# A change to a kernel

A Trainium2 kernel in raw Bass. Each change is traced through the code before it is run; then its result is given, and at the end why.

## The inputs

From the reference program:

~~~python
D_MODEL = 1024
BATCH = 1
SEQ = 512
DEPTH = 2
GRID_W = 64
CTX_LEN = 256
HEAD_DIM = 64
FOURIER_GROUPS = 4
FOURIER_GROUP_DIM = 64
FOURIER_WIDTH = FOURIER_GROUPS * FOURIER_GROUP_DIM
RET_HEADS = 4
RET_DK = 64
RET_DV = 64
RET_QK_WIDTH = RET_HEADS * RET_DK
RET_WIDTH = RET_HEADS * RET_DV
RET_CHUNK = 128
ATT_HEADS = 8
ATT_KV_HEADS = 2
ATT_GROUP = ATT_HEADS // ATT_KV_HEADS
ATT_WIDTH = ATT_HEADS * HEAD_DIM
ATT_KV_WIDTH = ATT_KV_HEADS * HEAD_DIM
WINDOW = 128
ATT_BLOCK = 128
KEY_SPAN = ATT_BLOCK + 2 * WINDOW
D_MIX = FOURIER_WIDTH + RET_WIDTH + ATT_WIDTH
D_FF = 2816
N_MOD = 9
ROPE_BASE = 10000.0
ROPE_AXIS_PAIRS = HEAD_DIM // 4
NORM_EPS = 1e-6
NEG_INF = -1e30
IN_SIZES = (FOURIER_WIDTH, RET_QK_WIDTH, RET_QK_WIDTH, RET_WIDTH, RET_WIDTH, ATT_WIDTH, ATT_KV_WIDTH, ATT_KV_WIDTH)
IN_OFFSETS = tuple(int(o) for o in np.cumsum(IN_SIZES)[:-1])
D_IN = int(sum(IN_SIZES))
kernel_name = 'hybrid_fourier_retention_swa_macaron_dit'
def setup_inputs(seed: int = 0) -> dict:
    key = jax.random.key(seed)
    ks = jax.random.split(key, 16)
    nrm = jax.random.normal
    f32 = jnp.float32
    x = nrm(ks[0], (BATCH, SEQ, D_MODEL), f32)
    c = nrm(ks[1], (BATCH, D_MODEL), f32)
    ctx = nrm(ks[2], (BATCH, CTX_LEN, D_MODEL), f32)
    c_ctx = nrm(ks[3], (D_MODEL,), f32)
    norm_w = 1.0 + 0.05 * nrm(ks[4], (DEPTH, 3, D_MODEL), f32)
    w_ada = nrm(ks[5], (DEPTH, D_MODEL, N_MOD * D_MODEL), f32) * (0.5 * D_MODEL ** -0.5)
    b_ada = 0.02 * nrm(ks[6], (DEPTH, N_MOD * D_MODEL), f32)
    ffn_w_in = nrm(ks[7], (DEPTH, 2, D_MODEL, 2 * D_FF), f32) * (D_MODEL ** -0.5)
    ffn_w_out = nrm(ks[8], (DEPTH, 2, D_FF, D_MODEL), f32) * (D_FF ** -0.5)
    w_in = nrm(ks[9], (DEPTH, D_MODEL, D_IN), f32) * (D_MODEL ** -0.5)
    w_o = nrm(ks[10], (DEPTH, D_MIX, D_MODEL), f32) * (D_MIX ** -0.5)
    base_logit = jnp.asarray(np.log(2.0 ** (5.0 + np.arange(RET_HEADS)) - 1.0).astype(np.float32))
    ret_decay = base_logit[None, None, :] + 0.1 * nrm(ks[11], (DEPTH, 2, RET_HEADS), f32)
    ret_gn_w = 1.0 + 0.05 * nrm(ks[12], (DEPTH, RET_WIDTH), f32)
    attn_sink = 0.5 * nrm(ks[13], (DEPTH, ATT_HEADS), f32)
    final_norm_w = 1.0 + 0.05 * nrm(ks[14], (D_MODEL,), f32)
    return {'x': x, 'c': c, 'ctx': ctx, 'c_ctx': c_ctx, 'norm_w': norm_w, 'w_ada': w_ada, 'b_ada': b_ada,
            'ffn_w_in': ffn_w_in, 'ffn_w_out': ffn_w_out, 'w_in': w_in, 'w_o': w_o, 'ret_decay': ret_decay,
            'ret_gn_w': ret_gn_w, 'attn_sink': attn_sink, 'final_norm_w': final_norm_w}
def setup_inputs(seed=0):
    import zlib
    import numpy as np
    out = dict(_drawn_inputs(seed))
    spreads = {}
    factors = {'ret_gn_w': 8.0, 'attn_sink': 44.893}
    for name, (base, spread) in spreads.items():
        noise = np.random.default_rng([zlib.crc32(name.encode()), seed]).standard_normal(out[name].shape)
        drawn = base * np.exp(spread * noise) if base else spread * noise
        out[name] = jnp.asarray(drawn.astype(out[name].dtype))
    for name, factor in factors.items():
        out[name] = (out[name] * factor).astype(out[name].dtype)
    return out
~~~

## The kernel

This version passes the check below. Parts that the changes do not touch are left out, as marked.

~~~python
import numpy as np
import concourse.bass as bass
from concourse import mybir
from contextlib import ExitStack
P = 128
D = 1024
KD = D // P
SEQ = 512
CTX = 256
TOK = SEQ + CTX
DEPTH = 2
DFF = 2816
HALF = DFF // P // 2
NMOD = 9
MT = NMOD * KD
HD = 64
RH = 4
AH = 8
EPS = 1e-6
NEG = -1e30
HALF_F = SEQ // 2 + 1
WIN_TILES = 16
F_T, RQ_T, RK_T, RV_T, RG_T, AQ_T, AK_T, AV_T = 0, 2, 4, 6, 8, 10, 14, 15
ROPE_TILES = [2, 3, 4, 5, 10, 11, 12, 13, 14]
AQ_COL = 1280
KV_HEADS = 2
GROUP = AH // KV_HEADS
# ... lines 28 to 32 left out
def constants():
# ... lines 34 to 40 left out
    ident = np.eye(P)
# ... lines 42 to 50 left out
    pairs = HD // 4
# ... lines 52 to 60 left out
def transformer(nc, x, c, ctx_in, c_ctx, norm_w, w_ada, b_ada, ffn_w_in, ffn_w_out, w_in, w_o,
# ... lines 62 to 68 left out
    with ctx:
        def sem(name):
            return ctx.enter_context(nc.semaphore(name))
# ... lines 72 to 77 left out
        at = nc.sbuf_base - total
# ... lines 79 to 82 left out
        def place(name, shape, dt, offset):
            return nc.alloc_sbuf_tensor_at(name, shape, dt, offset=offset)
        def sb(name, shape, dt=f32):
            return ctx.enter_context(nc.sbuf_tensor(name, shape, dt))
        h = place("h", [P, KD, TOK], f32, start["h"])
        xhi = place("xhi", [P, KD, TOK], f32r, start["xhi"])
        xlo = place("xlo", [P, KD, TOK], f32r, start["xlo"])
# ... lines 90 to 107 left out
        t0 = a0 + WIN_TILES * TOK * 4
# ... lines 109 to 121 left out
        state = place("state", [P, 5, RH * HD], f32, t0 + 3072)
        stmp = place("stmp", [P, RH * HD], f32, t0 + 3072 + 5120)
        sdec = [place(f"sdec{b}", [P, 2, P], f32, t0 + at) for b, at in enumerate((0, 1024, 2048, 14336))]
        osq = place("osq", [P, 2, TOK], f32, x0 + 4 * TOK * 4)
        zt = [a0 + k * TOK * 4 for k in range(WIN_TILES)]
        ak_hi = [place(f"ak_hi{v}", [P, TOK], f32r, (zt[1], zt[6])[v]) for v in range(KV_HEADS)]
        ak_lo = [place(f"ak_lo{v}", [P, TOK], f32r, (zt[7], m0 + 4 * TOK * 4)[v]) for v in range(KV_HEADS)]
        aq_st = [[place(f"aq_st{b}{v}", [P, TOK], f32r, ((start["ada"], start["ada"] + TOK * 4), (zt[4], zt[5]))[b][v])
# ... lines 130 to 137 stand in the diff
        consts = sb("consts", [P, 6 * P + 6])
        fold = consts[:, 5 * P:5 * P + 2]
        halves = consts[:, 5 * P + 2:5 * P + 4]
# ... lines 141 to 145 left out
        ident = consts[:, 0:P]
# ... lines 147 to 155 left out
        bias = sb("bias", [P, DEPTH * MT])
# ... lines 157 to 162 left out
        sink = sb("sink", [P, DEPTH * AH])
# ... lines 164 to 168 left out
        negm = sb("negm", [P, 4])
        esink = sb("esink", [P, 4])
        den = sb("den", [P, 4])
        rden = sb("rden", [P, 4])
        fstat = sb("fstat", [P, SEQ // P])
        pg = [ctx.enter_context(nc.psum_tensor(f"pg{i}", [P, 1024], f32)) for i in range(2)]
        pn = ctx.enter_context(nc.psum_tensor("pn", [P, 1024], f32))
        p67 = ctx.enter_context(nc.psum_tensor("p67", [P, 1024], f32))
        pa = [p67[:, 0:512], p67[:, 512:1024]]
# ... lines 178 to 213 left out
        s_coef = sem("coef_ready")
        s_ahi = {(m, hf): sem(f"a_hi{m}_{hf}") for m in (0, 2, 3, 5) for hf in range(2)}
        s_a = {(m, hf): sem(f"a_ready{m}_{hf}") for m in (0, 2, 3, 5) for hf in range(2)}
# ... lines 217 to 223 stand in the diff
        s_sc = sem("sine_half_copied")
        s_yc = sem("y_halves_combined")
        s_y = [sem(f"y_ready{l}") for l in range(DEPTH)]
# ... lines 227 to 230 left out
        s_dr = sem("decay_table")
        s_kd = sem("key_decays")
        s_qc = [sem(f"ret_queries_copied{l}") for l in range(DEPTH)]
# ... lines 234 to 247 stand in the diff
        s_qh = [sem(f"att_queries_hi{l}") for l in range(DEPTH)]
        s_ql = [sem(f"att_queries_lo{l}") for l in range(DEPTH)]
        s_as = [sem(f"att_scores{l}") for l in range(DEPTH)]
        s_nm = [sem(f"att_negmax{l}") for l in range(DEPTH)]
        s_den = [sem(f"att_den_read{l}") for l in range(DEPTH)]
        s_p = [sem(f"att_probs{l}") for l in range(DEPTH)]
        s_pt = [sem(f"att_probsT{l}") for l in range(DEPTH)]
        s_ptl = [sem(f"att_pt_local{l}") for l in range(DEPTH)]
# ... lines 256 to 262 stand in the diff
        s_fT = sem("final_transposed")
        s_fs = sem("final_stat")
        s_fo = sem("final_rows")
# ... lines 266 to 323 left out
        def ada_runs(i, n):
# ... lines 325 to 329 left out
            runs, at = [], 0
            if skip:
                runs, at = [(0, 1, None, l)], 1
            while at < min(count + skip, n):
# ... lines 334 to 336 left out
                at = end
            if at < n:
                runs.append((at, n, None, l))
# ... lines 340 to 343 left out
        def att_units(l):
            blocks = range(TOK // P if l < DEPTH - 1 else SEQ // P)
# ... lines 346 to 351 stand in the diff
            order = [4, 5, 1, 2, 0, 3] if l < DEPTH - 1 else [1, 2, 0, 3]
            return [(p, tt) for p in range(RH // 2) for tt in order]
# ... lines 354 to 356 left out
        def local_keys(n):
            if n >= SEQ // P:
                return 0, 0
            lo, hi = max(n - 1, 0), min(n + 1, SEQ // P - 1)
            return lo, hi - lo + 1
# ... lines 362 to 365 left out
        def _(sp):
# ... lines 367 to 388 left out
            def load_unit(i, s, j, src, wait):
                if wait is not None:
# ... lines 391 to 399 left out
            for i, (kind, l, m, hf, units, kt) in enumerate(phases):
# ... lines 401 to 417 left out
                if kind in ("in", "out"):
                    for a, e, b, layer in ada_runs(i, units // 2):
                        if i == 0 and a == 0:
                            load_unit(i, 0, 0, ffn_in_src(l, m, slice(0, P)), None)
                            load_unit(i, 1, 0, ffn_in_src(l, m, slice(DFF, DFF + P)), None)
                            for q in range(4):
                                for g in range(2):
                                    at = g * D + q * 2 * P
# ... lines 426 to 462 left out
                else:
                    with sp.Fori(0, units // 2) as j:
                        for s in range(2):
                            cols = ds(j * (2 * P) + s * P, P)
# ... lines 467 to 479 left out
        def _(pool):
# ... lines 481 to 483 left out
            def low(out, src, high):
                return nc.gpsimd.tensor_tensor(out, src, high.bitcast(f32), ALU.subtract)
            for l in range(DEPTH):
                tq = TOK if l < DEPTH - 1 else SEQ
# ... lines 488 to 491 left out
                for s in range(5):
                    pool.wait_ge(s_st[l], s + 1)
                    for own, tt in ((slice(0, HD), fwd[s + 1]), (slice(HD, P), bwd[s + 1])):
                        if tt * P < tq:
                            nc.gpsimd.tensor_copy(cross[own, tt], state[own, s]).then_inc(s_cr[l], 1)
                for v in range(KV_HEADS):
                    own = slice(HD * v, HD * v + HD)
                    pool.wait_ge(s_kh[l], 2 * v + 2)
# ... lines 500 to 511 stand in the diff
                parts = [(0, SEQ)] + ([(SEQ, TOK)] if t == TOK else [])
                last = None
                for k in range(kt):
                    if before is not None:
                        before(k)
                    for n, (w, v) in enumerate(((whi, hi), (whi, lo), (wlo, hi))):
                        for p0, p1 in parts:
                            last = nc.tensor.matmul(pg[s][:, p0:p1], w[:, s, k], v[:, k, p0:p1],
# ... lines 520 to 573 left out
            def last_pair(i, hi, lo):
                m, kt, j = next_norm(i), phases[i][5], phases[i][4] // 2 - 1
# ... lines 576 to 632 left out
            def mix(i, l):
                nt = TOK // P if l < DEPTH - 1 else SEQ // P
                tq = nt * P
# ... lines 636 to 638 left out
                for tt in range(nt):
                    if tt >= 2:
                        pe.wait_ge(s_pq[l][tt % 2], tt // 2)
# ... lines 642 to 648 stand in the diff
                for ft in range(2):
                    dst = (pn, pg[0])[ft]
                    for tt in range(nt):
                        for cs in range(2):
# ... lines 653 to 656 left out
                            else:
                                at = 512 * cs + HALF_F
# ... lines 659 to 673 left out
                def value_transposes():
                    pe.wait_ge(s_yhi[l], 1)
# ... lines 676 to 678 left out
                def chunk_kv(s):
# ... lines 680 to 683 left out
                        pe.wait_ge(s_st[l], s - 1)
                    for dr, tt in enumerate((fwd[s], bwd[s])):
                        for hd in range(RH):
# ... lines 687 to 693 stand in the diff
                    if r:
                        pe.wait_ge(s_sd[l], r)
                    for b in range(2):
                        own, at = slice(HD * b, HD * b + HD), 512 * b
                        last = nc.tensor.matmul(pg[1][:, at:at + P], z[own, RK_T + p, tt * P:(tt + 1) * P],
                                                z[own, RQ_T + p, tt * P:(tt + 1) * P], start=True, stop=True)
                    last.then_inc(s_s[l], 1)
                def values(r):
# ... lines 702 to 705 left out
                    for b in range(2):
                        hd = 2 * p + b
                        o = (pg[0], p67)[p][HD * b:HD * b + HD, tt * P:(tt + 1) * P]
                        nc.tensor.matmul(o, vret[:, tt, hd * HD:(hd + 1) * HD], sdec[r % 4][:, b],
                                         start=True, stop=False)
                        last = nc.tensor.matmul(o, cross[:, tt, hd * HD:(hd + 1) * HD],
# ... lines 712 to 723 stand in the diff
                    lo, nk = local_keys(n)
                    if q >= 2:
                        pe.wait_ge(s_p[l], q - 1)
                    if q % pair_units(l) == 0:
                        pe.wait_ge(s_ql[l], KV_HEADS * (t + 1))
                    w = aq_st[t % 2][s][:, n * P:(n + 1) * P]
                    if nk:
                        c0 = SEQ - nk * P
# ... lines 732 to 751 left out
                pe.wait_ge(s_yhi[l], 2)
# ... lines 753 to 759 left out
                pe.wait_ge(s_y[l], 3)
                pe.wait_ge(s_kl[l], 2 * KV_HEADS)
                att_scores(0)
                variance(1)
                def att_transpose(q):
                    n, t, s = units[q]
                    nk, nb = local_keys(n)[1], max(local_keys(n)[1], 1)
                    pe.wait_ge(s_p[l], q + 1)
                    if q >= 1:
                        pe.wait_ge(s_ptc[l], q)
                        pe.wait_ge(s_ptl[l], q)
                    for j in range(nk + 2):
# ... lines 772 to 805 stand in the diff
                    for a, e, b, _ in ada_runs(i, units // 2):
                        if hf == 0 and a == 0:
                            if i == 0:
# ... lines 809 to 845 left out
                else:
                    pe.wait_ge(s_y[l], y_count(l))
# ... lines 848 to 858 left out
        def _(act):
# ... lines 860 to 864 left out
            def split_hi(i, s, j, after=None):
# ... lines 866 to 868 left out
                nk = phases[i][5]
                nc.scalar.copy(whi[:, s, 0:nk], raw[:, s, 0:nk]).then_inc(s_whi[s], 1)
# ... lines 871 to 877 left out
            def square_part(i, part_, s):
# ... lines 879 to 885 left out
                nc.scalar.activation(xfull[:, s, p0:p1], h[:, KD - 2 + s, p0:p1], ACT.Square).then_inc(s_sq, 1)
# ... lines 887 to 904 left out
            def copy_first(q):
                act.wait_ge(s_ada_first, q + 1)
                nc.scalar.copy(part_first[:, q * 512:(q + 1) * 512], pa[0]).then_inc(s_part0[0], 1)
            copy_first(0)
            def decays():
                act.wait_ge(s_lgd, 1)
                link(nc.scalar.activation(lgt[:, 1], lgt[:, 0], ACT.Exp, scale=-1.0))
                nc.scalar.activation(lgt[:, 2], lgt[:, 1], ACT.Ln, bias=1.0).then_inc(s_lg, 1)
            def norm(i, m):
                def root(part_):
                    p0, p1 = norm_parts(m)[part_]
                    act.wait_ge(s_ss, 2 * m + part_ + 1)
                    link(nc.scalar.activation(rstd[:, p0:p1], pn[:, 512 * part_:512 * part_ + p1 - p0], ACT.Ln,
                                              bias=eps[:, :], scale=1.0 / D))
                    nc.scalar.activation(rstd[:, p0:p1], rstd[:, p0:p1], ACT.Exp, scale=-0.5).then_inc(s_r, 1)
                def shift_hi(part_, k):
# ... lines 921 to 923 left out
                    nc.scalar.activation(xhi[:, k, p0:p1], tnorm[:, k % 4, p0:p1], ACT.Identity,
                                         bias=mod[:, shift + k, v:v + 1]).then_inc(s_xh, 1)
# ... lines 926 to 948 left out
            def norm_context(m):
                shift = m // 3 * MT + m % 3 * 3 * KD
                p0, p1 = norm_parts(m)[1]
                for k in range(KD // 2, KD):
                    act.wait_ge(s_t, xn_count(m, 1, k))
                    nc.scalar.activation(xhi[:, k, p0:p1], tnorm[:, k % 4, p0:p1], ACT.Identity,
                                         bias=mod[:, shift + k, 1:2]).then_inc(s_xh, 1)
            def mix(i, l):
                nt = TOK // P if l < DEPTH - 1 else SEQ // P
                tq = nt * P
# ... lines 959 to 964 left out
                def att_keys_hi():
                    for v in range(KV_HEADS):
                        for half in range(2):
                            nc.scalar.copy(ak_hi[v][HD * half:HD * half + HD, :], z[HD * v:HD * v + HD, AK_T, :]
                                           ).then_inc(s_kh[l], 1)
                def att_queries_hi(t, v):
                    own = slice(HD * v, HD * v + HD)
# ... lines 972 to 987 stand in the diff
                    b = (2 * l + dr) * RH
                    nc.scalar.activation(kdec[:, :, dr], lg[:, b:b + RH], ACT.Exp, scale=kpos[:, dr:dr + 1])
                nc.scalar.activation(sdk[:, :], lgq[:, l], ACT.Exp, scale=float(P)).then_inc(s_kd, 1)
                for hd in range(RH):
                    nc.scalar.activation(qdt[:, hd], qpos, ACT.Exp, scale=lgq[:, l, hd:hd + 1])
                query_copies(0)
                act.wait_ge(s_da, l + 1)
                nc.scalar.activation(dec[:, :, :], dec[:, :, :], ACT.Exp).then_inc(s_de, 1)
                for hd in range(1, RH):
                    query_copies(hd)
                for ft in range(2):
# ... lines 999 to 1003 left out
                    nc.scalar.copy(xhi[:, ft, 0:tq], ysum[ft][:, 0:tq]).then_inc(s_yhi[l], 1)
                act.wait_ge(s_avt, l + 1)
                nc.scalar.copy(vatt[:, 0:4].rearrange("p a b -> p (a b)"), pn[:, 0:SEQ])
                nc.scalar.copy(vatt[:, 4:6].rearrange("p a b -> p (a b)"), pn[:, SEQ:TOK]).then_inc(s_va, 1)
# ... lines 1008 to 1011 left out
                att_queries_hi(0, 0)
                att_queries_hi(0, 1)
# ... lines 1014 to 1023 stand in the diff
                            act.wait_ge(s_pt[l], q - 1)
# ... lines 1025 to 1046 stand in the diff
                            act.wait_ge(s_s[l], len(ret_turns(l)))
                        act.wait_ge(s_as[l], q)
                        att_queries_hi(q // pair_units(l) + 1, at)
            for i, (kind, l, m, hf, units, kt) in enumerate(phases):
# ... lines 1051 to 1055 left out
                if kind == "in":
                    def step(f, nxt, jn, b):
# ... lines 1058 to 1063 left out
                        nc.scalar.activation(gate[:, 0:t], pg[0][:, 0:t], ACT.Silu).then_inc(s_free[0], 1)
# ... lines 1065 to 1090 left out
                else:
                    for n in range(WIN_TILES):
                        s, tw = n % 2, win_tokens(l, n)
                        act.wait_ge(s_unit[s], j0 + n // 2 + 1)
                        if RG_T <= n < AQ_T:
                            nc.scalar.activation(z[:, n, 0:tw], pg[s][:, 0:tw], ACT.Silu).then_inc(s_free[s], 1)
# ... lines 1097 to 1108 left out
            for tt in range(SEQ // P):
# ... lines 1110 to 1113 left out
                nc.scalar.activation(fstat[:, b], fstat[:, b], ACT.Exp, scale=-0.5).then_inc(s_fs, 1)
        @blk.vector
        def _(dve):
            chain = [0]
            def mark(ins):
                chain[0] += 1
                ins.then_inc(s_dv, 1)
                return chain[0]
            def link(ins):
                dve.wait_ge(s_dv, mark(ins))
            def split_lo(i, s, j):
                dve.wait_ge(s_whi[s], j + (pair0(i) + 1))
                nk = phases[i][5]
# ... lines 1127 to 1130 left out
            def sum_squares(m, k, s):
# ... lines 1132 to 1134 left out
                nc.vector.tensor_tensor(rstd[:, 0:t], rstd[:, 0:t], xfull[:, s, 0:t], ALU.add).then_inc(s_acc, 1)
# ... lines 1136 to 1138 left out
            nc.vector.tensor_copy(vecs[:, 0:68], pn[:, 2 * P:2 * P + 68]).then_inc(s_cols, 1)
# ... lines 1140 to 1151 left out
            def copy_first(q):
                dve.wait_ge(s_ada_first, q + 1)
                nc.vector.tensor_copy(part_first[:, q * 512:(q + 1) * 512], pa[1]).then_inc(s_part0[1], 1)
            def read_first(q):
# ... lines 1156 to 1163 left out
                nc.vector.scalar_tensor_tensor(acol[:, k], mod[:, KD + 2 * q:KD + 2 * q + 2], 1.0,
                                               vecs[:, k].unsqueeze(2).broadcast_to([P, 2, 2]),
                                               ALU.add, ALU.mult).then_inc(s_coef, 1)
# ... lines 1167 to 1170 left out
            def decays():
# ... lines 1172 to 1182 left out
                for l in range(DEPTH):
                    for dr in range(2):
                        own, b = slice(HD * dr, HD * dr + HD), (2 * l + dr) * RH
                        link(nc.vector.tensor_copy(lgq[own, l], lg[own, b:b + RH]))
            def sum_ada(t, i, q):
                dve.wait_ge(s_ada[q], i * 32 + (16 * (t - ADA_FIRST) + 32))
                for a in range(ADA_TILES // ADA_PIECES):
# ... lines 1190 to 1193 left out
                    else:
                        dve.wait_ge(s_sum, sum_value(t, i) + n)
                        ins = nc.vector.scalar_tensor_tensor(part[:, :], ada[q][:, a], cond2[:, n:n + 1], part[:, :],
# ... lines 1197 to 1231 left out
            def norm_scaled(m, part_, k):
# ... lines 1233 to 1238 left out
                nc.vector.scalar_tensor_tensor(tnorm[:, k % 4, p0:p1], h[:, k, p0:p1], acol[:, k, v:v + 1],
                                               rstd[:, p0:p1], ALU.mult, ALU.mult).then_inc(s_t, 1)
            def norm_low(m, part_, k):
# ... lines 1242 to 1244 left out
                nc.vector.scalar_tensor_tensor(xlo[:, k, p0:p1], tnorm[:, k % 4, p0:p1],
                                               mod[:, shift + k, v:v + 1], xhi[:, k, p0:p1].bitcast(f32),
                                               ALU.add, ALU.subtract).then_inc(s_xn, 1)
# ... lines 1248 to 1253 left out
            def norm(i, m):
                def scaled(part_, k):
                    norm_scaled(m, part_, k)
                def low(part_, k):
                    norm_low(m, part_, k)
# ... lines 1259 to 1300 left out
            def y_low(l, k, src, p0, p1, hi_count):
                dve.wait_ge(s_yhi[l], hi_count)
                nc.vector.tensor_sub(xlo[:, k, p0:p1], src, xhi[:, k, p0:p1].bitcast(f32)).then_inc(s_y[l], 1)
            def mix(i, l):
                nt = TOK // P if l < DEPTH - 1 else SEQ // P
                tq = nt * P
# ... lines 1307 to 1317 left out
                def decay_args():
# ... lines 1319 to 1321 left out
                    dve.wait_ge(s_dv, done)
# ... lines 1323 to 1327 left out
                def query_decay(hd):
                    dve.wait_ge(s_qc[l], hd + 1)
# ... lines 1330 to 1332 left out
                def decay_table():
                    dve.wait_ge(s_de, l + 1)
                    nc.vector.tensor_tensor(dec[:, :, :], dec[:, :, :],
                                            ident.unsqueeze(1).broadcast_to([P, RH, P]), ALU.add).then_inc(s_dr, 1)
                def block_copies(a):
# ... lines 1338 to 1343 left out
                    nc.vector.tensor_tensor(kdk[:, tt], kT.unsqueeze(2).broadcast_to([P, RH, 2, HD]),
                                            kdec[:, :, :].unsqueeze(3).broadcast_to([P, RH, 2, HD]), ALU.mult
                                            ).then_inc(s_v[l], 1)
                def next_state(s):
                    new = state[:, s]
                    kv = pn[:, s % 2 * 512:s % 2 * 512 + 256]
                    if s:
                        dve.wait_ge(s_st[l], s)
# ... lines 1352 to 1358 stand in the diff
                        nc.vector.tensor_copy(new, kv).then_inc(s_st[l], 1)
                turns = ret_turns(l)
                def decayed(r):
# ... lines 1362 to 1364 left out
                        dve.wait_ge(s_pv[l], r - 3)
                    src = pg[1][:, :].rearrange("p (b c) -> p b c", b=2)[:, :, 0:P]
# ... lines 1367 to 1373 stand in the diff
                decay_args()
                query_decay(0)
                decay_table()
                for hd in range(1, RH):
                    query_decay(hd)
# ... lines 1379 to 1383 left out
                def ret_post(p, stage):
# ... lines 1385 to 1393 left out
                    else:
                        nc.vector.tensor_sub(xlo[:, 2 + p, 0:tq], o, xhi[:, 2 + p, 0:tq].bitcast(f32)
                                             ).then_inc(s_y[l], 1)
# ... lines 1397 to 1408 left out
                for r in range(1, len(turns)):
                    decayed(r)
                    if r >= len(turns) - 2:
# ... lines 1412 to 1422 stand in the diff
                        w = (local_keys(n)[1] + 2) * P
# ... lines 1424 to 1457 stand in the diff
                j0 = pair0(i)
                more = i + 1 < len(phases)
                if kind in ("in", "win") and hf == 0:
                    norm(i - 1, m)
                if kind == "in":
                    def step(f, nxt, jn, b):
                        if b is not None:
# ... lines 1465 to 1522 left out
                else:
                    for n in range(WIN_TILES):
                        s = n % 2
                        if n in ROPE_TILES:
# ... lines 1527 to 1537 left out
                            nc.vector.tensor_tensor(zn, zn, swapped[:, :], ALU.add).then_inc(s_zr[l], 1)
# ... lines 1539 to 1547 left out
            for tt in range(SEQ // P):
# ... lines 1549 to 1551 left out
                nc.vector.scalar_tensor_tensor(osb[:, tt % 2], pfin[tt][:, :], fstat[:, tt:tt + 1],
                                               wfin[:, :], ALU.mult, ALU.mult).then_inc(s_fo, 1)
# ... lines 1554 to 1569 left out
~~~

## The check

Each version is built for the chip and then run in the instruction-level simulator with its race detector on. The run must end, and the outputs must be finite and agree with the reference within bounds. A version can fail by a data race, a semaphore race, a deadlock, NaN or inf, wrong values, a read of memory that it has not written, or a refusal by the build. The simulator fills memory that was never written with NaN and refuses most reads of bytes that still belong to an earlier tile.

## Change 1, to the kernel above

~~~diff
--- before.py
+++ after.py
@@ -130,8 +130,11 @@
                   for v in range(KV_HEADS)] for b in range(2)]
         vatt = place("vatt", [P, TOK // P, P], f32, zt[0])
         prob = place("prob", [P, 2, 640], f32, t0 + 3072)
-        probT = place("probT", [P, 2, 640], f32, t0 + 3072 + 5120)
-        otok = place("otok", [P, 2, P], f32, t0 + 3072 + 10240)
+        probT = [place(f"probT{b}", [P, 640], f32, at)
+                 for b, at in enumerate((t0 + 3072 + 5120, t0 + 3072 + 7680, zt[2], zt[3]))]
+        rden_b = place("rden_b", [P, 2, P], f32, t0 + 3072 + 10240)
+        rden_t = place("rden_t", [P, 2, P], f32, t0)
+        oatt = [place(f"oatt{b}", [P, P], f32, zt[2 + b] + 2560) for b in range(2)]
         wfin = place("wfin", [P, D], f32, x0)
         osb = place("osb", [P, 2, D], f32, x0 + D * 4)
         junk = place("junk", [P, D], f32, x0 + 3 * D * 4)
@@ -217,7 +220,7 @@
         s_zr = [sem(f"z_roped{l}") for l in range(DEPTH)]
         s_rope = [sem(f"rope_loaded{l}") for l in range(DEPTH)]
         s_dft = [sem(f"dft_loaded{l}") for l in range(DEPTH)]
-        s_f1 = [sem(f"f1_done{l}") for l in range(DEPTH)]
+        s_f1 = sem("f1_done")
         s_pq = [[sem(f"pq_ready{l}_{b}") for b in range(2)] for l in range(DEPTH)]
         s_f2 = [sem(f"f2_done{l}") for l in range(DEPTH)]
         s_yhi = [sem(f"y_hi{l}") for l in range(DEPTH)]
@@ -234,14 +237,14 @@
         s_qd = [sem(f"ret_queries_decayed{l}") for l in range(DEPTH)]
         s_va = sem("vatt_ready")
         s_avt = sem("vatt_transposed")
-        s_kv = [sem(f"chunk_kv{l}") for l in range(DEPTH)]
+        s_kv = sem("chunk_kv")
         s_st = [sem(f"state_ready{l}") for l in range(DEPTH)]
         s_cr = [sem(f"cross_ready{l}") for l in range(DEPTH)]
         s_s = [sem(f"ret_scores{l}") for l in range(DEPTH)]
         s_sd = [sem(f"ret_decayed{l}") for l in range(DEPTH)]
         s_pv = [sem(f"ret_pv{l}") for l in range(DEPTH)]
-        s_osq = [sem(f"ret_squares{l}") for l in range(DEPTH)]
-        s_var = [sem(f"ret_var{l}") for l in range(DEPTH)]
+        s_osq = sem("ret_squares")
+        s_var = sem("ret_var")
         s_rr = [sem(f"ret_rstd{l}") for l in range(DEPTH)]
         s_kh = [sem(f"att_keys_hi{l}") for l in range(DEPTH)]
         s_kl = [sem(f"att_keys_lo{l}") for l in range(DEPTH)]
@@ -256,7 +259,12 @@
         s_ptc = [sem(f"att_pt_ctx{l}") for l in range(DEPTH)]
         s_av = [sem(f"att_av{l}") for l in range(DEPTH)]
         s_o = [sem(f"att_out{l}") for l in range(DEPTH)]
-        s_oT = [sem(f"att_outT{l}") for l in range(DEPTH)]
+        s_rT = [sem(f"att_rdenT{l}") for l in range(DEPTH)]
+        s_es = sem("att_sink_shifted")
+        s_ee = sem("att_sink_exp")
+        s_rs = sem("att_rden_done")
+        s_rb = sem("att_rden_spread")
+        s_rt = sem("att_rdenT_copied")
         s_dv = sem("dve_chain")
         s_ac = sem("act_chain")
         s_wf = sem("wfin_loaded")
@@ -346,6 +354,10 @@
             return [(n, t, s) for t in range(GROUP) for n in blocks for s in range(KV_HEADS)]
         def pair_units(l):
             return len(att_units(l)) // GROUP
+        def f1_count(l, tt):
+            return l * (TOK // P) + tt + 1
+        def pair_count(l, pr):
+            return sum(len(att_units(a)) // 2 for a in range(l)) + pr + 1
         turn_order = [4, 5, 0, 3, 1, 2]
         fwd, bwd = [4, 5, 0, 1, 2, 3], [5, 4, 3, 2, 1, 0]
         def ret_turns(l):
@@ -500,12 +512,42 @@
                     for half in range(2):
                         low(ak_lo[v][HD * half:HD * half + HD, :], z[own, AK_T, :], ak_hi[v][own, :]
                             ).then_inc(s_kl[l], 1)
-                for t in range(GROUP):
-                    for v in range(KV_HEADS):
-                        own, oth = slice(HD * v, HD * v + HD), slice(HD - HD * v, 2 * HD - HD * v)
-                        st = aq_st[t % 2][v]
-                        pool.wait_ge(s_qh[l], KV_HEADS * t + v + 1)
-                        low(st[oth, 0:tq], z[own, AQ_T + t, 0:tq], st[own, 0:tq]).then_inc(s_ql[l], 1)
+                def query_low(t, v):
+                    own, oth = slice(HD * v, HD * v + HD), slice(HD - HD * v, 2 * HD - HD * v)
+                    st = aq_st[t % 2][v]
+                    pool.wait_ge(s_qh[l], KV_HEADS * t + v + 1)
+                    low(st[oth, 0:tq], z[own, AQ_T + t, 0:tq], st[own, 0:tq]).then_inc(s_ql[l], 1)
+                for v in range(KV_HEADS):
+                    query_low(0, v)
+                pool.wait_ge(s_ql[l], KV_HEADS)
+                units = att_units(l)
+                pairs = len(units) // 2
+                for pr in range(pairs + 3):
+                    if pr < pairs:
+                        n, t, _ = units[2 * pr]
+                        p = slice(pr % 2 * 2, pr % 2 * 2 + 2)
+                        hd = l * AH + t
+                        pool.wait_ge(s_nm[l], 2 * pr + 2)
+                        nc.gpsimd.tensor_tensor(esink[:, p], negm[:, p], sink[:, hd:hd + GROUP + 1:GROUP], ALU.add
+                                                ).then_inc(s_es, 1)
+                        pool.wait_ge(s_p[l], 2 * pr + 2)
+                        pool.wait_ge(s_ee, pair_count(l, pr))
+                        nc.gpsimd.tensor_tensor(rden[:, p], den[:, p], esink[:, p], ALU.add).then_inc(s_den[l], 1)
+                        at = pr % (pair_units(l) // 2) - 1
+                        if t + 1 < GROUP and 0 <= at < KV_HEADS:
+                            pool.wait_ge(s_den[l], pr + 1)
+                            query_low(t + 1, at)
+                            pool.wait_ge(s_ql[l], KV_HEADS * (t + 1) + at + 1)
+                    if pr >= 3:
+                        out = pr - 3
+                        n, t, _ = units[2 * out]
+                        cols = slice(n * P, (n + 1) * P)
+                        pool.wait_ge(s_yhi[l], 3 + out)
+                        low(xlo[:, 4 + t, cols], oatt[out % 2][:, :], xhi[:, 4 + t, cols]).then_inc(s_y[l], 1)
+                    if pr < pairs:
+                        pool.wait_ge(s_rs, pair_count(l, pr))
+                        nc.gpsimd.tensor_copy(rden_b[:, pr % 2].rearrange("p (s f) -> p s f", s=2),
+                                              rden[:, p].unsqueeze(2).broadcast_to([P, 2, HD])).then_inc(s_rb, 1)
         @blk.tensor
         def _(pe):
             def split_product(s, kt, i, hi, lo, t, before):
@@ -642,7 +684,7 @@
                     for ft in range(2):
                         last = nc.tensor.matmul(pa[tt % 2][:, ft * 256:ft * 256 + 256],
                                                 z[:, F_T + ft, tt * P:(tt + 1) * P], cs64, start=True, stop=True)
-                    last.then_inc(s_f1[l], 1)
+                    last.then_inc(s_f1, 1)
                 for b in range(2):
                     pe.wait_ge(s_pq[l][b], nt // 2)
                 pe.wait_ge(s_dft[l], 16)
@@ -687,7 +729,7 @@
                             at = s % 2 * 512 + hd * HD
                             last = nc.tensor.matmul(pn[HD * dr:HD * dr + HD, at:at + HD], kdk[:, tt, hd, dr],
                                                     vret[:, tt, hd * HD:(hd + 1) * HD], start=True, stop=True)
-                    last.then_inc(s_kv[l], 1)
+                    last.then_inc(s_kv, 1)
                 turns = ret_turns(l)
                 def scores(r):
                     p, tt = turns[r]
@@ -712,12 +754,12 @@
                                                 qd[hd][:, tt * P:(tt + 1) * P], start=False, stop=True)
                     last.then_inc(s_pv[l], 1)
                 def variance(p):
-                    pe.wait_ge(s_osq[l], p + 1)
+                    pe.wait_ge(s_osq, 2 * l + p + 1)
                     if p:
                         pe.wait_ge(s_rr[l], p)
                     for p0, p1 in [(0, SEQ)] + ([(SEQ, TOK)] if tq == TOK else []):
                         last = nc.tensor.matmul(pn[:, p0:p1], block, osq[:, p, p0:p1], start=True, stop=True)
-                    last.then_inc(s_var[l], 1)
+                    last.then_inc(s_var, 1)
                 units = att_units(l)
                 def att_scores(q):
                     n, t, s = units[q]
@@ -772,34 +814,36 @@
                         dst = j * P if j < nb else 512 + (j - nb) * P
                         last = nc.tensor.transpose(pn[:, dst:dst + P], prob[:, q % 2, j * P:(j + 1) * P], ident)
                     last.then_inc(s_pt[l], 1)
-                def att_values(q):
-                    n, t, s = units[q]
+                def att_values(pr):
+                    n, t, _ = units[2 * pr]
                     lo, nk = local_keys(n)
-                    if q == 0:
+                    if pr == 0:
                         pe.wait_ge(s_y[l], 4)
-                    pe.wait_ge(s_ptc[l], q + 1)
-                    pe.wait_ge(s_ptl[l], q + 1)
-                    if s == 0 and q >= 4:
-                        pe.wait_ge(s_y[l], 3 + q // 2)
+                    pe.wait_ge(s_ptc[l], 2 * pr + 2)
+                    pe.wait_ge(s_ptl[l], 2 * pr + 2)
+                    if pr >= 2:
+                        pe.wait_ge(s_o[l], pr - 1)
                     tiles = [lo + j for j in range(nk)] + [4, 5]
                     for j, kt in enumerate(tiles):
-                        last = nc.tensor.matmul(pa[q // 2 % 2][:, s * HD:(s + 1) * HD], probT[:, q % 2, j * P:(j + 1) * P],
-                                                vatt[:, kt, s * HD:(s + 1) * HD],
-                                                start=(j == 0), stop=(j == len(tiles) - 1))
+                        for s in range(KV_HEADS):
+                            own = slice(s * HD, (s + 1) * HD)
+                            last = nc.tensor.matmul(pa[pr % 2][own, 0:P], vatt[:, kt, own],
+                                                    probT[(2 * pr + s) % 4][:, j * P:(j + 1) * P],
+                                                    start=(j == 0), stop=(j == len(tiles) - 1))
                     last.then_inc(s_av[l], 1)
-                def att_out(pr):
-                    pe.wait_ge(s_o[l], pr + 1)
-                    nc.tensor.transpose(pa[pr % 2][:, P:2 * P], otok[:, pr % 2], ident).then_inc(s_oT[l], 1)
+                def att_rden(pr):
+                    pe.wait_ge(s_rb, pair_count(l, pr))
+                    nc.tensor.transpose(pa[pr % 2][:, P:2 * P], rden_b[:, pr % 2], ident).then_inc(s_rT[l], 1)
                 att_scores(1)
                 for q in range(len(units) + 3):
-                    if q >= 4 and q % 2 == 0:
-                        att_out((q - 4) // 2)
                     if q + 2 < len(units):
                         att_scores(q + 2)
+                    if q >= 4 and q % 2 == 0 and q < len(units) + 3:
+                        att_rden((q - 4) // 2)
                     if q < len(units):
                         att_transpose(q)
-                    if 1 <= q <= len(units):
-                        att_values(q - 1)
+                    if q >= 2 and q % 2 == 0 and q <= len(units):
+                        att_values((q - 2) // 2)
             for i, (kind, l, m, hf, units, kt) in enumerate(phases):
                 t = tokens(i)
                 if kind == "in":
@@ -972,16 +1016,16 @@
                     nc.scalar.copy(aq_st[t % 2][v][own, 0:tq], z[own, AQ_T + t, 0:tq]).then_inc(s_qh[l], 1)
                 def squares(p):
                     act.wait_ge(s_pv[l], nt * (p + 1))
-                    nc.scalar.activation(osq[:, p, 0:tq], (pg[0], p67)[p][:, 0:tq], ACT.Square).then_inc(s_osq[l], 1)
+                    nc.scalar.activation(osq[:, p, 0:tq], (pg[0], p67)[p][:, 0:tq], ACT.Square).then_inc(s_osq, 1)
                 def ret_rstd(p):
-                    act.wait_ge(s_var[l], p + 1)
+                    act.wait_ge(s_var, 2 * l + p + 1)
                     link(nc.scalar.activation(osq[:, p, 0:tq], pn[:, 0:tq], ACT.Ln, bias=eps[:, :]))
                     nc.scalar.activation(osq[:, p, 0:tq], osq[:, p, 0:tq], ACT.Exp, scale=-0.5).then_inc(s_rr[l], 1)
                 act.wait_ge(s_zr[l], len(ROPE_TILES))
                 act.wait_ge(s_unit[1], pair0(i) + WIN_TILES // 2)
                 nc.scalar.preload_act_table_set("natural_log_exp_and_others")
                 for tt in range(0, nt, 2):
-                    act.wait_ge(s_f1[l], tt + 1)
+                    act.wait_ge(s_f1, f1_count(l, tt))
                     length = SEQ if tt < SEQ // P else CTX
                     nc.scalar.mul(pq[:, tt], pa[0], float((length * HD) ** -0.5)).then_inc(s_pq[l][0], 1)
                 for dr in range(2):
@@ -1014,10 +1058,14 @@
                 squares(1)
                 ret_rstd(1)
                 units = att_units(l)
-                for q in range(len(units) + 4):
+                for q in range(len(units) + 5):
+                    if q >= 2 and q % 2 == 0 and q <= len(units):
+                        pr = (q - 2) // 2
+                        p = slice(pr % 2 * 2, pr % 2 * 2 + 2)
+                        act.wait_ge(s_es, pair_count(l, pr))
+                        nc.scalar.activation(esink[:, p], esink[:, p], ACT.Exp).then_inc(s_ee, 1)
                     if q < len(units):
                         n, t, s = units[q]
-                        hd = l * AH + t + GROUP * s
                         w = (local_keys(n)[1] + 2) * P
                         act.wait_ge(s_nm[l], q + 1)
                         if q >= 2:
@@ -1025,22 +1073,25 @@
                         if q >= 4:
                             act.wait_ge(s_den[l], q // 2 - 1)
                         b = slice(q % 4, q % 4 + 1)
-                        nc.scalar.activation(esink[:, b], sink[:, hd:hd + 1], ACT.Exp, bias=negm[:, b])
                         nc.scalar.activation(prob[:, q % 2, 0:w], pg[q % 2][:, TOK - w:TOK], ACT.Exp,
                                              bias=negm[:, b], accum_out=den[:, b]).then_inc(s_p[l], 1)
                     if 1 <= q <= len(units):
                         nk = local_keys(units[q - 1][0])[1]
                         nb = max(nk, 1)
                         act.wait_ge(s_pt[l], q)
-                        if q >= 3:
-                            act.wait_ge(s_av[l], q - 2)
-                        nc.scalar.copy(probT[:, (q - 1) % 2, nb * P:(nk + 2) * P], pn[:, 512:512 + (nk + 2 - nb) * P]
+                        if q >= 5:
+                            act.wait_ge(s_av[l], (q - 5) // 2 + 1)
+                        nc.scalar.copy(probT[(q - 1) % 4][:, nb * P:(nk + 2) * P], pn[:, 512:512 + (nk + 2 - nb) * P]
                                        ).then_inc(s_ptc[l], 1)
-                    if q >= 4 and q % 2 == 0:
+                    if q >= 4 and q % 2 == 0 and q < len(units) + 3:
                         pr = (q - 4) // 2
+                        act.wait_ge(s_rT[l], pr + 1)
+                        nc.scalar.copy(rden_t[:, pr % 2], pa[pr % 2][:, P:2 * P]).then_inc(s_rt, 1)
+                    if q >= 6 and q % 2 == 0:
+                        pr = (q - 6) // 2
                         n, t, _ = units[2 * pr]
-                        act.wait_ge(s_oT[l], pr + 1)
-                        nc.scalar.copy(xhi[:, 4 + t, n * P:(n + 1) * P], pa[pr % 2][:, P:2 * P]).then_inc(s_yhi[l], 1)
+                        act.wait_ge(s_o[l], pr + 1)
+                        nc.scalar.copy(xhi[:, 4 + t, n * P:(n + 1) * P], oatt[pr % 2][:, :]).then_inc(s_yhi[l], 1)
                     at = q % pair_units(l) - 2
                     if q // pair_units(l) + 1 < GROUP and 0 <= at < KV_HEADS:
                         if q == 2:
@@ -1352,7 +1403,7 @@
                         old = state[:, s - 1].rearrange("p (h d) -> p h d", h=RH)
                         link(nc.vector.tensor_tensor(stmp[:, :].rearrange("p (h d) -> p h d", h=RH), old,
                                                      sdk[:, :].unsqueeze(2).broadcast_to([P, RH, HD]), ALU.mult))
-                    dve.wait_ge(s_kv[l], s + 1)
+                    dve.wait_ge(s_kv, 5 * l + s + 1)
                     if s:
                         nc.vector.tensor_tensor(new, kv, stmp[:, :], ALU.add).then_inc(s_st[l], 1)
                     else:
@@ -1367,7 +1418,7 @@
                     nc.vector.tensor_tensor(sdec[r % 4][:, :, :], src, dec[:, 2 * p:2 * p + 2], ALU.mult
                                             ).then_inc(s_sd[l], 1)
                 for tt in range(1, nt, 2):
-                    dve.wait_ge(s_f1[l], tt + 1)
+                    dve.wait_ge(s_f1, f1_count(l, tt))
                     length = SEQ if tt < SEQ // P else CTX
                     nc.vector.tensor_scalar(pq[:, tt], pa[1], float((length * HD) ** -0.5), None, ALU.mult
                                             ).then_inc(s_pq[l][1], 1)
@@ -1412,11 +1463,16 @@
                         for stage in range(2):
                             ret_post(0, 2 * (r - len(turns) + 2) + stage)
                 units = att_units(l)
-                for q in range(-1, len(units) + 3):
+                for q in range(-1, len(units) + 4):
                     if q == 1:
                         for stage in range(4):
                             ret_post(1, stage)
-                    pr = (q - 3) // 2 if q >= 3 and q % 2 and q < len(units) + 2 else None
+                    if 1 <= q <= len(units):
+                        nb = max(local_keys(units[q - 1][0])[1], 1)
+                        dve.wait_ge(s_pt[l], q)
+                        if q >= 5:
+                            dve.wait_ge(s_av[l], (q - 5) // 2 + 1)
+                        nc.vector.tensor_copy(probT[(q - 1) % 4][:, 0:nb * P], pn[:, 0:nb * P]).then_inc(s_ptl[l], 1)
                     if q + 1 < len(units):
                         n, t, s = units[q + 1]
                         hd = l * AH + t + GROUP * s
@@ -1424,34 +1480,23 @@
                         b = slice((q + 1) % 4, (q + 1) % 4 + 1)
                         dve.wait_ge(s_as[l], q + 2)
                         max_done = mark(nc.vector.reduce_max(mx[:, b], pg[(q + 1) % 2][:, TOK - w:TOK], AX.X))
-                    if pr is not None:
-                        dve.wait_ge(s_p[l], 2 * pr + 2)
+                    if q >= 3 and q % 2 and q < len(units) + 2:
+                        pr = (q - 3) // 2
                         p = slice(pr % 2 * 2, pr % 2 * 2 + 2)
-                        nc.vector.tensor_tensor(rden[:, p], den[:, p], esink[:, p], ALU.add).then_inc(s_den[l], 1)
+                        dve.wait_ge(s_den[l], pr + 1)
+                        nc.vector.reciprocal(rden[:, p], rden[:, p]).then_inc(s_rs, 1)
                     if q + 1 < len(units):
                         dve.wait_ge(s_dv, max_done)
                         nc.vector.tensor_scalar(negm[:, b], mx[:, b], sink[:, hd:hd + 1], -1.0, ALU.max, ALU.mult
                                                 ).then_inc(s_nm[l], 1)
-                    if pr is not None:
-                        dve.wait_ge(s_den[l], pr + 1)
-                        rden_done = mark(nc.vector.reciprocal(rden[:, p], rden[:, p]))
-                    if 1 <= q <= len(units):
-                        nb = max(local_keys(units[q - 1][0])[1], 1)
-                        dve.wait_ge(s_pt[l], q)
-                        if q >= 3:
-                            dve.wait_ge(s_av[l], q - 2)
-                        nc.vector.tensor_copy(probT[:, (q - 1) % 2, 0:nb * P], pn[:, 0:nb * P]).then_inc(s_ptl[l], 1)
-                    if pr is not None:
-                        dve.wait_ge(s_av[l], 2 * pr + 2)
-                        dve.wait_ge(s_dv, rden_done)
-                        nc.vector.tensor_tensor(otok[:, pr % 2].rearrange("p (s f) -> p s f", s=2),
-                                                pa[pr % 2][:, 0:P].rearrange("p (s f) -> p s f", s=2),
-                                                rden[:, p].unsqueeze(2).broadcast_to([P, 2, HD]), ALU.mult
+                    if q >= 5 and q % 2:
+                        pr = (q - 5) // 2
+                        dve.wait_ge(s_rt, pair_count(l, pr))
+                        dve.wait_ge(s_av[l], pr + 1)
+                        if pr >= 2:
+                            dve.wait_ge(s_y[l], 4 + pr - 1)
+                        nc.vector.tensor_tensor(oatt[pr % 2][:, :], pa[pr % 2][:, 0:P], rden_t[:, pr % 2], ALU.mult
                                                 ).then_inc(s_o[l], 1)
-                    if q >= 4 and q % 2 == 0:
-                        out = (q - 4) // 2
-                        n, t, _ = units[2 * out]
-                        y_low(l, 4 + t, pa[out % 2][:, P:2 * P], n * P, (n + 1) * P, 3 + out)
             dve.wait_ge(s_cond, 5)
             for i, (kind, l, m, hf, units, kt) in enumerate(phases):
                 t = tokens(i)
~~~

### Trace

1. Hunks in the diff's order.
 - Placement: `probT` becomes four [P,640] buffers (two in t0, two in zt[2], zt[3]); `otok` gives way to `rden_b`; `rden_t` at t0; `oatt` in the tails of zt[2], zt[3].
 - Semaphores: `s_f1`, `s_kv`, `s_osq`, `s_var` become single; `s_oT` goes; `s_rT`, `s_es`, `s_ee`, `s_rs`, `s_rb`, `s_rt` arrive.
 - Helpers `f1_count`, `pair_count`.
 - Pool: sink shift, den sum, spread of rden, low output halves, later query lows.
 - PE: values per pair with transposed output in `pa`; `att_rden`.
 - ACT: paired sink exponent, `probT` index, `rden_t` copy, `oatt` copy.
 - DVE: reciprocal, `oatt` product; `otok` and `y_low` of attention go.

2. Bytes. `probT[0]` is t0+8192..10752, `probT[1]` t0+10752..13312, `rden_b` t0+13312..14336, and `sdec[3]` starts at t0+14336. `rden_t` covers `sdec[0]`, t0..1024. A zt slot is 768*4 = 3072 bytes: `probT[2]` takes 2560 and `oatt[0]` the last 512. These fit. zt[2], zt[3] are z tiles 2 and 3, the retention queries.

3. Can retention queries still be read when `probT[2]` is first written (unit 2, q=3)? ACT at the end of q=2 executes `act.wait_ge(s_s[l], len(ret_turns(l)))`, so all retention scores are done. DVE waits `s_pt` 3, after those scores on PE, whose matmuls the Trainium skill (TensorE page) says complete in program order. `sdec[0]` is last read by `values`; ACT passed `s_pv` in `squares(1)` before writing `rden_t` at q=4. Lines 109 to 121 may place more in these slots; they are left out.

4. Merged counts. Layer 0 gives six `s_f1` increments, and `f1_count(1,0)` = 7. `s_kv`: five steps a layer, `5*l+s+1`. `s_osq` and `s_var`: two a layer. `pair_count`: layer 0 has 48 units, 24 pairs, so layer 1 begins at 25; layer 1 has 32 units. Each of the five new global semaphores gets one increment per pair from one engine. All counts agree. Net semaphores: -4 -2 +2 +5 = +1; the total is not printed in full.

5. First trips, looking for a cycle. Pool pr=0 waits `s_nm` 2 (DVE q=-1 and 0), adds, gives `s_es` 1. It waits `s_p` 2 (ACT q=1) and `s_ee` 1 (ACT q=2 top, needing only `s_es` 1). `s_den` 1 follows. DVE q=3 waits `s_pt` 3, which needs transposes of unit 2, `s_p` 3 from ACT q=2. Then it takes `s_den` 1 and gives `s_rs` 1; Pool spreads, `s_rb` 1. PE q=4 runs `att_scores(6)` needing `s_p` 5 from ACT q=4; that needs `s_es` 2 at the top, from Pool pr=1 with `s_nm` 4, already given at DVE q=2. ACT then needs `s_rT` 1, after its `s_p` 5. No cycle.

6. Middle trip, pair k. ACT q=2k+4 waits `s_rT` k+1; PE gives it at q=2k+4 before `att_transpose`, requiring `s_rb` from Pool k, hence DVE's reciprocal at q=2k+3. DVE q=2k+5 forms `oatt` after `s_rt` (ACT q=2k+4), `s_av` k+1 (PE q=2k+2), and `s_y` 4+k-1. The latter is out k-2, done in Pool iteration k+1 after ACT q=2k+2's `s_yhi`, which needs `s_o` k-1 from DVE q=2k+1. DVE's own reciprocal at q=2k+5 precedes and needs only Pool's earlier `s_den`. `att_values(k)` at PE q=2k+2 needs `s_o` k-1, from DVE q=2k+1. All point backward.

7. Query lows. In layer 1 `pair_units` is 8. Pool performs `query_low(t+1, 1)` at pr = base/2+2, after `s_ee` from the top of ACT q=base+6. PE needs it in `att_scores(base+8)`, issued at q=base+6. Does the ACT top need PE q=base+6? It needs ACT q=base+5, thus `s_pt` base+5 from PE q=base+4, and `s_es`. It closes. `s_qh` came from ACT q=base+2 and base+3.

8. Last trip, 48 units. DVE ends at q=51: `oatt` of pair 23; the reciprocal of 23 is at q=49. ACT ends at 52: `rden_t` 23 at q=50, copy 23 at q=52. PE ends at q=50 with `att_rden(23)`; `att_values(23)` at q=48. Pool ends at pr=26, out 23. DVE q=51 needs `s_y` 26, out 21, Pool pr=24, needing ACT q=48. Complete.

9. Small buffers. `negm` slots of pair k are rewritten by DVE at q=2k+3; the `dve.wait_ge(s_den[l], pr + 1)` just above has pr=k, after Pool's read and `s_p` 2k+2. `den` reuse at ACT q=2k+4 waits `s_den` k+1. `esink` is rewritten by Pool after `s_rs` of that pair, which follows its sum. `rden` is rewritten two pairs later: the spread copy has been followed by `s_rb`, `s_rT`, ACT's wait at q=2k+4, then `s_p` 2k+6, which Pool awaits. The same chain protects `rden_b` from PE's read. `rden_t` pair k+2 is written at ACT q=2k+8, after its wait on `s_o` k+1 at q=2k+6.

10. `oatt` has two readers, ACT and Pool. `dve.wait_ge(s_y[l], 4 + pr - 1)` follows Pool's low of pr-2, which itself followed ACT's `s_yhi`. Both are done. `probT`: unit q-1 replaces unit q-5, and `s_av` (q-5)//2+1 is that unit's pair. Closed for ACT and DVE.

11. `s_y` now has DVE then Pool as incrementers. Can Pool's first meet a wait meant for DVE's fourth? `att_values(0)` waits `s_y` 4, then gives `s_av`, DVE gives `s_o`, ACT `s_yhi`, then Pool. Ordered; pair totals still add one each.

12. PSUM. Two accumulation groups interleave in one bank: `pa[pr % 2][own, 0:P]`, own 0:64 and 64:128. The PSUM page of the Trainium skill says groups in different quadrants of one bank are independent. The `ident` transpose into columns P:2P comes after both groups stop; it clears bits, not data. ACT reads that bank after `s_rT`; DVE reads it after `s_rt`; the next `att_values` there waits `s_o`. No two engines meet. Pool touches only SBUF operands; DVE's product has one PSUM input.

13. Values. Output is [64 features, 128 tokens] from stationary `vatt` [128,64] and moving `probT` [128,128]. `rden_b` rows are tokens, columns (s,f); transposed it matches `oatt`. `sink[:, hd:hd+GROUP+1:GROUP]` gives heads t and t+4; its last index is 15 of 16. exp(sink + negm) equals the former bias form. The maximum includes the sink, so the denominator is at least about 1.

14. Weighing. No printed line leaves an access unordered or a wait unmet. The riskiest new access is the rewriting of `oatt` against Pool's late read, closed by `dve.wait_ge(s_y[l], 4 + pr - 1)`. Remaining doubt lies in the left-out placements around zt[2], zt[3] and the semaphore total. A pass is forecast.

Verdict before the run: it passes the check (chance of passing: 83 in 100).

### Result

The version passed the check. It also gave the right result on a Trainium2 chip.

## Why change 1 passed

A near version deadlocked:

~~~text
DeadlockException: Deadlock detected!
simulate(): machine quiescent with 20 timeline(s) still parked — deadlock:
  Core 0: DVE waits for PE, PE waits for PL, PL waits for DVE.
  The program has branches, so an instruction said to be still to come may never run.
  Core 0: DVE is stuck at I-13745 (EventSemaphore, just before kernel.py:1476): att_probsT1 (Sem231) is 6 and must be >=
~~~

From that version to this one:

~~~diff
--- before.py
+++ after.py
@@ -534,4 +534,9 @@
                         pool.wait_ge(s_ee, pair_count(l, pr))
                         nc.gpsimd.tensor_tensor(rden[:, p], den[:, p], esink[:, p], ALU.add).then_inc(s_den[l], 1)
+                        at = pr % (pair_units(l) // 2) - 1
+                        if t + 1 < GROUP and 0 <= at < KV_HEADS:
+                            pool.wait_ge(s_den[l], pr + 1)
+                            query_low(t + 1, at)
+                            pool.wait_ge(s_ql[l], KV_HEADS * (t + 1) + at + 1)
                     if pr >= 3:
                         out = pr - 3
@@ -541,13 +546,7 @@
                         low(xlo[:, 4 + t, cols], oatt[out % 2][:, :], xhi[:, 4 + t, cols]).then_inc(s_y[l], 1)
                     if pr < pairs:
-                        t = units[2 * pr][1]
                         pool.wait_ge(s_rs, pair_count(l, pr))
                         nc.gpsimd.tensor_copy(rden_b[:, pr % 2].rearrange("p (s f) -> p s f", s=2),
                                               rden[:, p].unsqueeze(2).broadcast_to([P, 2, HD])).then_inc(s_rb, 1)
-                        at = pr % (pair_units(l) // 2) - 1
-                        if t + 1 < GROUP and 0 <= at < KV_HEADS:
-                            pool.wait_ge(s_rb, pair_count(l, pr))
-                            query_low(t + 1, at)
-                            pool.wait_ge(s_ql[l], KV_HEADS * (t + 1) + at + 1)
         @blk.tensor
         def _(pe):
~~~

The tightest place is layer 1, where `pair_units(1)` is 8. PE at q=6 issues `att_scores(8)`, which waits `s_ql` 4. The fourth increment is Pool's `query_low(1, 1)` at pr=2. In this version it stands right after Pool's `s_den` increment and needs `s_nm` 6, `s_p` 6 and `s_ee`. Those come from DVE q=4, ACT q=5 and the top of ACT q=6, and none of them needs PE q=6.

The near version put `query_low` after `pool.wait_ge(s_rs, pair_count(l, pr))`. The reciprocal of pair 2 runs at DVE q=7, behind `dve.wait_ge(s_pt[l], q)`. The seventh transpose is issued at PE q=6, behind `att_scores(8)`. So DVE waits for PE, PE for Pool and Pool for DVE, the cycle of the message. `att_probsT1` at 6 fits, with 7 as the likely value needed, since the message is cut.

Layer 0 has 12 units per t: `att_scores(12)` is issued at q=10, which leaves slack.

The rule comes from the code and the message: a producer on an in-order queue must not stand behind a wait that its consumer's later work meets.

The trace in hindsight. The forecast was right. Step 7 decided it: it named `query_low(t+1, 1)` at pr = base/2+2, `att_scores(base+8)` at q=base+6, and a chain reaching only PE q=base+4. It left out Pool's earlier `s_rs` wait of pair base/2+1, which is met at DVE q=base+5 and also needs nothing from PE later than q=base+4 (`s_pt` base+5, `s_as` base+7). The pass settles, for the check, the doubts about zt[2] and zt[3] in step 3 and about the semaphore total in step 4, both of which rested on left-out lines. The result on the chip was right as well.

To carry over. When work moves to another engine's in-order queue, trace every wait ahead of each producer there, in the layer with the fewest units between producer and consumer, and check that none needs an instruction queued behind the consumer.
